# A change to a kernel

A Trainium2 kernel in raw Bass. Each change is traced through the code before it is run; then its result is given, and at the end why.

## The inputs

From the reference program:

~~~python
D_MODEL = 1024
BATCH = 1
SEQ = 1024
DEPTH = 1
MEM_LEN = 256
EPS = 1e-6
CONV_WIDTH = 3
A_WIDTH = D_MODEL // 2
HEAD_DIM = 64
ATTN_WIDTH = D_MODEL // 2
N_Q_HEADS = ATTN_WIDTH // HEAD_DIM
N_KV_HEADS = N_Q_HEADS // 4
KV_WIDTH = N_KV_HEADS * HEAD_DIM
WINDOW = 128
BLOCK = 128
ROPE_THETA = 500000.0
ROT_DIM = HEAD_DIM // 4
MEM_HEADS = 4
MEM_HEAD_DIM = D_MODEL // 8
MEM_WIDTH = MEM_HEADS * MEM_HEAD_DIM
N_BRANCHES = 3
IN_SIZES = (A_WIDTH, A_WIDTH, A_WIDTH, A_WIDTH,
            ATTN_WIDTH, KV_WIDTH, KV_WIDTH, ATTN_WIDTH,
            MEM_WIDTH, MEM_WIDTH,
            N_BRANCHES * D_MODEL)
IN_WIDTH = sum(IN_SIZES)
kernel_name = "hybrid_gated_conv_swa_memxattn_block"
_drawn_inputs = setup_inputs
def setup_inputs(seed: int = 0) -> dict:
    key = jax.random.key(seed)
    ks = jax.random.split(key, 14)
    f32 = jnp.float32
    nrm = lambda k, shape, fan_in: jax.random.normal(k, shape, f32) * (fan_in ** -0.5)
    gain = lambda k, shape: 1.0 + 0.05 * jax.random.normal(k, shape, f32)
    return {
        "x": jax.random.normal(ks[0], (BATCH, SEQ, D_MODEL), f32),
        "mem": jax.random.normal(ks[1], (BATCH, MEM_LEN, D_MODEL), f32),
        "g_pre": gain(ks[2], (DEPTH, D_MODEL)),
        "w_in": nrm(ks[3], (DEPTH, D_MODEL, IN_WIDTH), D_MODEL),
        "w_conv": nrm(ks[4], (DEPTH, CONV_WIDTH, A_WIDTH), CONV_WIDTH),
        "attn_sink": 0.5 * jax.random.normal(ks[5], (DEPTH, N_Q_HEADS), f32),
        "g_mem": gain(ks[6], (DEPTH, D_MODEL)),
        "w_mem_kv": nrm(ks[7], (DEPTH, D_MODEL, 2 * MEM_WIDTH), D_MODEL),
        "w_up_a": nrm(ks[8], (DEPTH, A_WIDTH, D_MODEL), A_WIDTH),
        "w_up_b": nrm(ks[9], (DEPTH, ATTN_WIDTH, D_MODEL), ATTN_WIDTH),
        "w_up_m": nrm(ks[10], (DEPTH, MEM_WIDTH, D_MODEL), MEM_WIDTH),
        "w_out": nrm(ks[11], (DEPTH, D_MODEL, D_MODEL), D_MODEL),
        "g_post": gain(ks[12], (DEPTH, D_MODEL)),
    }
def setup_inputs(seed=0):
    import zlib
    import numpy as np
    out = dict(_drawn_inputs(seed))
    spreads = {}
    factors = {'attn_sink': 64.0, 'g_mem': 8.0, 'w_up_b': 5.012}
    for name, (base, spread) in spreads.items():
        noise = np.random.default_rng([zlib.crc32(name.encode()), seed]).standard_normal(out[name].shape)
        drawn = base * np.exp(spread * noise) if base else spread * noise
        out[name] = __import__('jax').numpy.asarray(drawn.astype(out[name].dtype))
    for name, factor in factors.items():
        out[name] = (out[name] * factor).astype(out[name].dtype)
    return out
~~~

## The kernel

This version passes the check below. Parts that the changes do not touch are left out, as marked.

~~~python
from contextlib import ExitStack, contextmanager
import numpy as np
import concourse.bass as bass
from concourse import mybir
P = 128
D = 1024
SEQ = 1024
KC = D // P
NB = SEQ // P
HALF = 512
AW = D // 2
AC = AW // P
HEAD = 64
GROUP = 4
HEADS = 8
MEM = 256
MHEADS = 4
WIN = 3 * P
EPS = 1e-6
ROPE_THETA = 500000.0
ROT = HEAD // 4
F32 = mybir.dt.float32
F32R = mybir.dt.float32r
ALU = mybir.AluOpType
ACT = mybir.ActivationFunctionType
AX = mybir.AxisListType
T_QKV = 0
T_CONV = T_QKV + 2 + AC
T_MA = T_CONV + 4 * AC
T_ZB = T_MA + 2 * KC
T_MQ = T_ZB + AC
T_MEM = T_MQ + AC
T_MB = T_MEM + 2 * MHEADS
T_ZM = T_MB + 2 * KC
T_MM = T_ZM + AC
T_OUT = T_MM + 2 * KC
# ... lines 37 to 42 left out
def await_count(eng, sem, count):
    if not (isinstance(count, int) and count == 0):
        eng.wait_ge(sem, count)
class Chain:
    def __init__(self, eng, sem):
        self.eng, self.sem, self.base, self.inside, self.turn = eng, sem, 0, 0, None
    def link(self, ins):
        self.inside += 1
        ins.then_inc(self.sem, 1)
        at = self.base + self.inside
        if self.turn is not None:
            i, first, per = self.turn
            at = (i - first) * per + at if first else i * per + at
        self.eng.wait_ge(self.sem, at)
    @contextmanager
    def loop(self, first, end, per):
        self.base, self.inside = self.base + self.inside, 0
        with self.eng.Fori(first, end) as i:
            self.turn = (i, first, per)
            yield i
        assert self.inside == per, (self.inside, per)
        self.base, self.inside, self.turn = self.base + per * (end - first), 0, None
def hybrid_layer(nc, x, mem, w8, wup, wmem, wout, g_pre, g_mem, g_post, w_conv, sink,
                 cos, sin, mask, ident_in, out):
    ctx = ExitStack()
    with ctx:
        def sb(name, shape, dt=F32):
            return ctx.enter_context(nc.sbuf_tensor(name, shape, dt))
        def psum(name, shape):
            return ctx.enter_context(nc.psum_tensor(name, shape, F32))
        def sem(name):
            return ctx.enter_context(nc.semaphore(name))
# ... lines 75 to 79 left out
        raw = sb("raw", [P, 2, D])
        w_hi = sb("w_hi", [P, 2, D], F32R)
        w_lo = sb("w_lo", [P, 2, D], F32R)
        with nc.sbuf_tensor("area_a", [P, AREA_A], F32) as area_a:
# ... lines 84 to 91 left out
        st = sb("st", [P, 12, 8])
# ... lines 93 to 108 left out
        rot_t = area_m[:, ROT0:ROT0 + SEQ]
        vT = area_m[:, VT0:VT0 + SEQ]
        mkT = area_a[:, MK0:MK0 + MHEADS * MEM].rearrange("p (h m) -> p h m", h=MHEADS)
        mv = area_a[:, MV0:MV0 + 2 * AW].rearrange("p (b d) -> p b d", b=2)
        memx = area_a[:, MX0:MX0 + 2 * D].rearrange("p (b d) -> p b d", b=2)
        mn_hi = area_r[:, MNH0:MNH0 + KC * MEM].rearrange("p (k m) -> p k m", k=KC)
        mn_lo = area_r[:, MNL0:MNL0 + KC * MEM].rearrange("p (k m) -> p k m", k=KC)
        mprobs = area_a[:, MP0:MP0 + MHEADS * MEM].rearrange("p (h m) -> p h m", h=MHEADS)
        mprobsT = area_a[:, MPT0:MPT0 + 2 * MHEADS * P].rearrange("p (b h q) -> p b h q", b=2, h=MHEADS)
        mqz = area_a[:, MQZ0:MQZ0 + MHEADS * P].rearrange("p (h q) -> p h q", h=MHEADS)
        wout_raw = area_a[:, 0:KC * D]
        gpostb = area_a[:, GP0:GP0 + D]
        tout = area_a[:, TO0:TO0 + 2 * D].rearrange("p (b d) -> p b d", b=2)
        wo_hi = h_hi[:, :, :].rearrange("p k s -> p (k s)")
        wo_lo = h_lo[:, :, :].rearrange("p k s -> p (k s)")
        mb_hi = w_hi[:, :, :].rearrange("p b d -> p (b d)")
        mb_lo = w_lo[:, :, :].rearrange("p b d -> p (b d)")
        pm = psum("pm", [P, 2, SEQ])
        sa = psum("sa", [P, 3, HALF])
        pv = psum("pv", [P, HALF])
        x_landed = [sem(f"x_landed{b}") for b in range(NB)]
        ident_landed = sem("ident_landed")
        small_landed = sem("small_landed")
        st_cleared = sem("st_cleared")
        rope_landed = sem("rope_landed")
# ... lines 134 to 138 left out
        stored = [sem(f"stored{p}") for p in range(2)]
# ... lines 140 to 143 left out
        tile_done = sem("tile_done")
        up_half_done = sem("up_half_done")
        drained = [sem(f"drained{p}") for p in range(2)]
        swapped, roped = sem("swapped"), sem("roped")
        v_turned, v_made = sem("v_turned"), sem("v_made")
        sig_made, y_made, y_hi_made, y_ready = sem("sig_made"), sem("y_made"), sem("y_hi_made"), sem("y_ready")
        q_staged, v_staged = sem("q_staged"), sem("v_staged")
        scored, masked, nm_ready, exped = sem("scored"), sem("masked"), sem("nm_ready"), sem("exped")
        p_ready, turned, pt_act, pt_dve = sem("p_ready"), sem("turned"), sem("pt_act"), sem("pt_dve")
        pv_done, o_taken = sem("pv_done"), sem("o_taken")
        memx_ready, mem_turned, mn_made = sem("memx_ready"), sem("mem_turned"), sem("mn_made")
        mq_staged, mscored, mnm_ready, mexped = sem("mq_staged"), sem("mscored"), sem("mnm_ready"), sem("mexped")
        mp_ready, mturned, merged_done = sem("mp_ready"), sem("mturned"), sem("merged_done")
        wo_hi_made, wo_lo_made = sem("wo_hi_made"), sem("wo_lo_made")
        mb_hi_made, mb_lo_made = sem("mb_hi_made"), sem("mb_lo_made")
        sq_made, out_var, out_root, out_ready = sem("sq_made"), sem("out_var"), sem("out_root"), sem("out_ready")
        act_chain, dve_chain = sem("act_chain"), sem("dve_chain")
        block = ctx.enter_context(nc.Block())
        @block.sync
        def _(sp):
            for b in range(NB):
                sp.dma_start(area_m[:, b * D:(b + 1) * D], x[b * P:(b + 1) * P, :]).then_inc(x_landed[b], 16)
                if b == 1:
                    sp.dma_start(ident[:, :], ident_in).then_inc(ident_landed, 16)
                    sp.dma_start(gpre[:, :], g_pre).then_inc(ident_landed, 16)
                if b == 5:
                    sp.dma_start(raw[:, 0, :], w8[0]).then_inc(raw_landed[0], 16)
            sp.dma_start(raw[:, 1, :], w8[1]).then_inc(raw_landed[1], 16)
            for dst, src in ((gmem[:, :], g_mem), (wconv[:, :, :], w_conv), (sinkb[:, :], sink), (maskb[:, :], mask)):
                sp.dma_start(dst, src).then_inc(small_landed, 16)
# ... lines 174 to 176 left out
            with sp.Fori(1, T_MA // 2) as i:
                for p in range(2):
                    sp.wait_ge(lo_made, 2 * i + (p - 1))
                    sp.dma_start(raw[:, p, :], w8[2 * i + p]).then_inc(raw_landed[p], 16)
            def merge_loads(sp, i, t0, w8_0, up0):
                sp.wait_ge(lo_made, 2 * i + (t0 - 1))
                sp.dma_start(raw[:, 0, :], w8[i + w8_0]).then_inc(raw_landed[0], 16)
                sp.wait_ge(lo_made, 2 * i + t0)
                sp.dma_start(raw[:, 1, 0:AW], wup[i + up0]).then_inc(raw_landed[1], 16)
            with sp.Fori(0, KC) as i:
                merge_loads(sp, i, T_MA, T_MA, 0)
            n8 = T_MA + KC
            with sp.Fori(0, AC) as i:
                for p in range(2):
                    sp.wait_ge(lo_made, 2 * i + (T_ZB + p - 1))
                    sp.dma_start(raw[:, p, :], w8[2 * i + (n8 + p)]).then_inc(raw_landed[p], 16)
            n8 += 2 * AC
            sp.wait_ge(pv_done, 2 * NB)
            for b in range(2):
                sp.dma_start(memx[:, b, :], mem[b * P:(b + 1) * P, :]).then_inc(mem_landed, 16)
            with sp.Fori(0, MHEADS) as i:
                for p in range(2):
                    sp.wait_ge(lo_made, 2 * i + (T_MEM + p - 1))
                    sp.dma_start(raw[:, p, :], wmem[2 * i + p]).then_inc(raw_landed[p], 16)
            with sp.Fori(0, KC) as i:
                merge_loads(sp, i, T_MB, n8, KC)
            n8 += KC
            with sp.Fori(0, AC // 2) as i:
                for p in range(2):
                    sp.wait_ge(lo_made, 2 * i + (T_ZM + p - 1))
                    sp.dma_start(raw[:, p, :], w8[2 * i + (n8 + p)]).then_inc(raw_landed[p], 16)
            n8 += AC
            with sp.Fori(0, KC) as i:
                merge_loads(sp, i, T_MM, n8, 2 * KC)
            sp.wait_ge(y_ready, 3 * AC)
            for n in range(2):
                sp.dma_start(wout_raw[:, n * KC * HALF:(n + 1) * KC * HALF], wout[n]).then_inc(wout_landed[n], 16)
            sp.dma_start(gpostb, g_post).then_inc(gpost_landed, 16)
            sp.wait_ge(lo_made, T_OUT)
            for p in range(2):
                sp.dma_start(raw[:, p, :], x[p * P:(p + 1) * P, :]).then_inc(xres_landed[p], 16)
            with sp.Fori(0, NB // 2 - 1) as i:
                for p in range(2):
                    sp.wait_ge(out_ready, 2 * i + (p + 1))
                    sp.dma_start(out[bass.ds((2 * i + p) * P, P), :], tout[:, p, :]).then_inc(stored[p], 16)
                    sp.dma_start(raw[:, p, :], x[bass.ds((2 * i + (p + 2)) * P, P), :]).then_inc(xres_landed[p], 16)
            for b in range(NB - 2, NB):
                sp.wait_ge(out_ready, b + 1)
                sp.dma_start(out[b * P:(b + 1) * P, :], tout[:, b % 2, :]).then_inc(stored[b % 2], 16)
            for p in range(2):
                sp.wait_ge(stored[p], 16 * (NB // 2))
        @block.gpsimd
        def _(pool):
            def low_part(p, nth, width=D):
                pool.wait_ge(hi_made, nth)
                nc.gpsimd.tensor_tensor(w_lo[:, p, 0:width], raw[:, p, 0:width], w_hi[:, p, 0:width].bitcast(F32),
                                        ALU.subtract).then_inc(lo_made, 1)
            low_part(0, 1)
            pool.wait_ge(x_turned, 8)
            nc.gpsimd.memset(q_swap, 0.0).then_inc(rope_landed, 16)
            low_part(1, 2)
            for t0, end, width in ((2, T_MA, D), (T_MA, T_ZB, AW), (T_ZB, T_MEM, D),
                                   (T_MB + 2, T_ZM, AW), (T_ZM, T_MM, D), (T_MM, T_OUT, AW)):
                if t0 == T_MB + 2:
                    pool.wait_ge(lo_made, t0)
                with pool.Fori(t0 // 2, end // 2) as i:
                    low_part(0, 2 * i + 1)
                    low_part(1, 2 * i + 2, width)
        @block.tensor
        def _(pe):
            def product(t_half, p, chunks, src_hi, src_lo, nth, first=0, last=None, ready=None):
                last = 2 * chunks if last is None else last
                if first == 0:
                    await_count(pe, drained[p], t_half)
                for step in range(first, last):
                    half, k = divmod(step, chunks)
# ... lines 253 to 262 left out
                    if step == 2 * chunks - 1:
                        mm.then_inc(tile_done, 1)
                    elif k == chunks - 1 and chunks == AC:
                        mm.then_inc(up_half_done, 1)
            def from_h(i, t0, q=0, first=0, last=None, ready=None):
                product((t0 + q) // 2 + i, q % 2, KC, h_hi, h_lo, 2 * i + (t0 + q + 1),
                        first, last, ready)
            def from_y(i, t0, first=0, last=None):
                product(t0 // 2 + i, 1, AC, y_hi, y_lo, 2 * i + (t0 + 2), first, last)
            spare = [sa[:, 0, :], sa[:, 1, :], sa[:, 2, :], pv[:, :]]
            def turn_x(n):
                half, k = divmod(n, KC)
                if k == 0:
                    pe.wait_ge(xs_made, 2 * half + 2)
                if n >= 4:
                    pe.wait_ge(h_made, n - 3)
                for b in range(4):
                    src = area_m[:, (4 * half + b) * D + k * P:(4 * half + b) * D + (k + 1) * P]
                    mm = pe.transpose(spare[n % 4][:, b * P:(b + 1) * P], src, ident[:, :])
                mm.then_inc(x_turned, 1)
            def turn_then_wait(step):
                if step % KC == 0:
                    for n in range(step, step + 4):
                        turn_x(n)
                elif step % KC <= 4:
                    turn_x(step + 3)
                pe.wait_ge(h_made, step + 1)
# ... lines 290 to 300 left out
            def conv_tile(j, q):
                product(2 * j + (T_CONV + q) // 2, q % 2, KC, h_hi, h_lo, 4 * j + (T_CONV + q + 1))
# ... lines 303 to 305 left out
            def scores(i, g, window):
                if g == 0:
                    pe.wait_ge(q_staged, i + 1)
                for h in range(GROUP):
                    b = h % 2
                    if h < 2:
                        await_count(pe, pt_dve, 2 * i + g)
                        await_count(pe, pt_act, 4 * i + 2 * g)
                        pe.wait_ge(v_made, 2)
                    else:
                        pe.wait_ge(masked, 8 * i + (4 * g + h - 1))
                    pe.matmul(sa[:, b, 0:WIN], qz[:, g, h, :], window, start=True, stop=True).then_inc(scored, 1)
            def turn_probs(i, g):
                pe.wait_ge(p_ready, 2 * i + (g + 1))
                for j, bank in enumerate((2, 0, 1)):
                    for h in range(GROUP):
                        mm = pe.transpose(sa[:, bank, h * P:(h + 1) * P], probs[:, h, j * P:(j + 1) * P], ident[:, :])
                    mm.then_inc(turned, 1)
            def values(i, g):
                if g == 0:
                    pe.wait_ge(v_staged, i + 1)
                    await_count(pe, o_taken, i)
                for j in range(3):
                    if j == 1:
                        pe.wait_ge(pt_dve, 2 * i + (g + 1))
                    else:
                        pe.wait_ge(pt_act, 4 * i + (2 * g + 1 + j // 2))
                    mm = pe.matmul(pv[:, :], vwin[:, j, g, :], probsT[:, j, :, :].rearrange("p h q -> p (h q)"),
                                   start=(g == 0 and j == 0), stop=(g == 1 and j == 2))
                mm.then_inc(pv_done, 1)
# ... lines 336 to 375 left out
            for n in range(MHEADS):
# ... lines 377 to 379 left out
                for which, (w, m) in enumerate(parts):
                    if which == 2:
                        pe.wait_ge(lo_made, t + 1)
                    for k in range(KC):
                        mm = pe.matmul(pm[:, p, 0:MEM], w[:, p, k * P:(k + 1) * P], m[:, k, :],
                                       start=(which == 0 and k == 0), stop=(which == 2 and k == KC - 1))
                mm.then_inc(tile_done, 1)
            pe.wait_ge(drained[1], (T_MEM + MHEADS) // 2)
            for n in range(MHEADS):
                p, t = n % 2, T_MEM + MHEADS + n
                pe.wait_ge(hi_made, t + 1)
                for which, (w, m) in enumerate(parts):
                    if which == 2:
                        pe.wait_ge(lo_made, t + 1)
                    for kk in range(2):
                        for b in range(2):
# ... lines 396 to 399 left out
                            if n < MHEADS - 1 and which == 0 and kk == 0 and b == 0:
                                mm.then_inc(drained[p], 1)
                mm.then_inc(tile_done, 1)
            with pe.Fori(0, KC) as i:
                from_h(i, T_MB, 0, 0, 3)
                pe.wait_ge(mq_staged, i + 1)
                pe.wait_ge(drained[1], (T_MEM + 8) // 2)
                for b in range(2):
                    pe.wait_ge(*((pt_act, i + 4 * NB), (pt_dve, i + 2 * NB))[b])
                    for h in range(2 * b, 2 * b + 2):
                        mm = pe.matmul(sa[:, b, (h % 2) * MEM:(h % 2 + 1) * MEM], mqz[:, h, :], mkT[:, h, :],
                                       start=True, stop=True)
                    mm.then_inc(mscored, 1)
                from_h(i, T_MB, 0, 3)
                pe.wait_ge(mp_ready, i + 1)
                for b in range(2):
                    for h in range(MHEADS):
                        mm = pe.transpose(sa[:, b, h * P:(h + 1) * P], mprobs[:, h, b * P:(b + 1) * P], ident[:, :])
                    mm.then_inc(mturned, 1)
                pe.wait_ge(y_ready, 2 * AC)
                from_y(i, T_MB, 0, 6)
# ... lines 421 to 423 left out
                for h in range(MHEADS):
                    for b in range(2):
                        mm = pe.matmul(pv[:, h * P:(h + 1) * P], mv[:, b, h * P:(h + 1) * P], mprobsT[:, b, h, :],
                                       start=(b == 0), stop=(b == 1))
                mm.then_inc(pv_done, 1)
                from_y(i, T_MB, 6)
            with pe.Fori(0, AC // 2) as i:
                for q in range(2):
                    from_h(i, T_ZM, q)
            with pe.Fori(0, KC) as i:
                from_h(i, T_MM)
                pe.wait_ge(y_ready, 3 * AC)
                from_y(i, T_MM)
            def out_block(i, p, first=False):
                b_no = 2 * i + p
                pe.wait_ge(drained[p], T_OUT // 2 + i)
                pe.wait_ge(mb_hi_made, b_no + 2)
                pe.wait_ge(mb_lo_made, b_no + 2)
                for half in range(2):
                    for k in range(KC):
                        if first:
                            pe.wait_ge(wo_lo_made, half * KC + k + 1)
                        n = half * KC + k
                        hi = mb_hi[:, (p * KC + k) * P:(p * KC + k + 1) * P]
                        lo = mb_lo[:, (p * KC + k) * P:(p * KC + k + 1) * P]
                        dst = pm[:, p, half * HALF:(half + 1) * HALF]
                        pe.matmul(dst, hi, wo_hi[:, n * HALF:(n + 1) * HALF], start=(k == 0), stop=False)
                        pe.matmul(dst, lo, wo_hi[:, n * HALF:(n + 1) * HALF], start=False, stop=False)
                        mm = pe.matmul(dst, hi, wo_lo[:, n * HALF:(n + 1) * HALF], start=False, stop=(k == KC - 1))
                mm.then_inc(tile_done, 1)
            out_block(0, 0, first=True)
            out_block(0, 1)
            with pe.Fori(1, NB // 2) as i:
                for p in range(2):
                    out_block(i, p)
        @block.scalar
        def _(act):
            def split_next(p, t_half, nth):
                act.wait_ge(raw_landed[p], 16 * t_half + 16)
                nc.scalar.activation(w_hi[:, p, :], raw[:, p, :], ACT.Copy).then_inc(hi_made, 1)
            def after_tile(t0, per, i, p):
                act.wait_ge(tile_done, per * i + (t0 + 1))
                split_next(p, (per // 2) * i + (t0 + 2) // 2, per * i + (t0 + 3))
            act.wait_ge(st_cleared, 1)
            nc.scalar.activation(st[:, 11, 0:1], st[:, 10, 0:1], ACT.Sqrt)
            def high_of_h(n):
                half, k = divmod(n, KC)
                bank = [sa[:, 0, :], sa[:, 1, :], sa[:, 2, :], pv[:, :]][n % 4]
                act.wait_ge(x_turned, n + 1)
                nc.scalar.activation(h_hi[:, k, half * HALF:(half + 1) * HALF], bank, ACT.Identity,
                                     scale=gpre[:, k:k + 1]).then_inc(h_hi_made, 1)
            def square_sum(b):
                act.wait_ge(x_landed[b], 16)
                nc.scalar.activation(area_a[:, b * D:(b + 1) * D], area_m[:, b * D:(b + 1) * D],
                                     ACT.Square, accum_out=st[:, 0, b:b + 1]).then_inc(ssq_act, 1)
            def roots(pair):
                cols = slice(2 * pair, 2 * pair + 2)
                act.wait_ge(var_made, pair + 1)
                nc.scalar.activation(st[:, 2, cols], st[:, 1, cols], ACT.Sqrt).then_inc(root_made, 1)
            for b in range(5):
                square_sum(b)
# ... lines 485 to 502 left out
            for q in range(2 + AC):
                p = q % 2
                act.wait_ge(tile_done, q + 1)
                if q == 1:
                    nc.scalar.copy(vT, pm[:, 1, :]).then_inc(drained[1], 1)
                else:
                    n = q if q == 0 else q - 1
# ... lines 510 to 527 left out
            def conv_tiles(j):
                act.wait_ge(tile_done, 4 * j + (T_CONV + 1))
                act.wait_ge(drained[1], 2 * j + T_CONV // 2)
                nc.scalar.copy(conv_c, pm[:, 0, :]).then_inc(drained[0], 1)
                split_next(0, 2 * j + (T_CONV + 2) // 2, 4 * j + (T_CONV + 3))
                after_tile(T_CONV + 1, 4, j, 1)
                after_tile(T_CONV + 2, 4, j, 0)
            def conv_z(j):
                act.wait_ge(tile_done, 4 * j + (T_CONV + 4))
                act.wait_ge(drained[1], 2 * j + (T_CONV // 2 + 1))
                nc.scalar.activation(sig, pm[:, 1, :], ACT.Sigmoid).then_inc(sig_made, 1)
                split_next(1, 2 * j + (T_CONV + 5) // 2, 4 * j + (T_CONV + 6))
                act.wait_ge(y_made, j + 1)
                nc.scalar.activation(y_hi[:, j, :], sig, ACT.Copy).then_inc(y_hi_made, 1)
# ... lines 542 to 544 left out
            def exps(i, g):
                act.wait_ge(nm_ready, 2 * i + (g + 1))
                nc.scalar.activation(st[:, 4, 4:8], st[:, 4, 0:4], ACT.Exp)
                for h in range(GROUP):
                    ins = nc.scalar.activation(probs[:, h, :], probs[:, h, :], ACT.Exp,
                                               bias=st[:, 3, h:h + 1], accum_out=st[:, 5, h:h + 1])
                ins.then_inc(exped, 1)
            def take_probs(i, g):
                await_count(act, pv_done, 2 * i + g)
                for n, (j, bank) in enumerate(((0, 2), (2, 1))):
                    act.wait_ge(turned, 6 * i + (3 * g + j + 1))
                    nc.scalar.copy(probsT[:, j, :, :],
                                   sa[:, bank, :].rearrange("p (h q) -> p h q", h=GROUP)).then_inc(pt_act, 1)
            def merge_a(i):
                take_probs(i, 0)
                exps(i, 1)
                act.wait_ge(tile_done, 2 * i + (T_MA + 1))
                act.wait_ge(drained[1], i + T_MA // 2)
                nc.scalar.activation(sig, pm[:, 0, :], ACT.Sigmoid).then_inc(drained[0], 1)
                split_next(0, i + (T_MA + 2) // 2, 2 * i + (T_MA + 3))
                take_probs(i, 1)
                act.wait_ge(tile_done, 2 * i + (T_MA + 2))
                split_next(1, i + (T_MA + 2) // 2, 2 * i + (T_MA + 4))
# ... lines 568 to 575 left out
            def gated(i, q, t0, n0):
                p = q
                act.wait_ge(tile_done, 2 * i + (t0 + q + 1))
                act.wait_ge(y_ready, 2 * i + (n0 + q))
                nc.scalar.activation(sig, pm[:, p, :], ACT.Sigmoid).then_inc(sig_made, 1)
                split_next(p, i + (t0 + q + 2) // 2, 2 * i + (t0 + q + 3))
                act.wait_ge(y_made, 2 * i + (n0 + q + 1))
                nc.scalar.activation(y_hi[:, 2 * i + q, :], sig, ACT.Copy).then_inc(y_hi_made, 1)
# ... lines 584 to 591 left out
            for n in range(2 * MHEADS):
                p, t = n % 2, T_MEM + n
                act.wait_ge(tile_done, t + 1)
                if n < MHEADS:
                    nc.scalar.copy(mkT[:, n, :], pm[:, p, 0:MEM]).then_inc(drained[p], 1)
                elif n == 2 * MHEADS - 1:
                    nc.scalar.copy(mv, pm[:, 1, :].rearrange("p (b d) -> p b d", b=2)).then_inc(drained[1], 1)
                split_next(p, (t + 2) // 2, t + 3)
            act.wait_ge(y_ready, 2 * AC)
            with act.Fori(0, KC) as i:
# ... lines 602 to 606 left out
                ins.then_inc(mexped, 1)
                act.wait_ge(tile_done, 2 * i + (T_MB + 1))
                nc.scalar.activation(sig, pm[:, 0, :], ACT.Sigmoid).then_inc(drained[0], 1)
                split_next(0, i + (T_MB + 2) // 2, 2 * i + (T_MB + 3))
                act.wait_ge(mturned, 2 * i + 1)
                act.wait_ge(pv_done, i + 2 * NB)
                nc.scalar.copy(mprobsT[:, 0, :, :],
                               sa[:, 0, :].rearrange("p (h q) -> p h q", h=MHEADS)).then_inc(pt_act, 1)
                act.wait_ge(tile_done, 2 * i + (T_MB + 2))
                split_next(1, i + (T_MB + 2) // 2, 2 * i + (T_MB + 4))
            act.wait_ge(merged_done, KC)
            with act.Fori(0, AC // 2) as i:
                for q in range(2):
                    gated(i, q, T_ZM, 2 * AC)
            def gate_m(i, more):
                act.wait_ge(tile_done, 2 * i + (T_MM + 1))
                act.wait_ge(merged_done, i + KC)
                nc.scalar.activation(sig, pm[:, 0, :], ACT.Sigmoid).then_inc(drained[0], 1)
                if more:
                    split_next(0, i + (T_MM + 2) // 2, 2 * i + (T_MM + 3))
                    act.wait_ge(tile_done, 2 * i + (T_MM + 2))
                    split_next(1, i + (T_MM + 2) // 2, 2 * i + (T_MM + 4))
            act.wait_ge(y_ready, 3 * AC)
# ... lines 630 to 632 left out
            def wout_high(steps):
                for n in steps:
                    act.wait_ge(wout_landed[n // KC], 16)
                    nc.scalar.activation(wo_hi[:, n * HALF:(n + 1) * HALF], wout_raw[:, n * HALF:(n + 1) * HALF],
                                         ACT.Copy).then_inc(wo_hi_made, 1)
            def merged_high(p, at, k0=0, k1=KC):
                dst = mb_hi[:, (p * KC + k0) * P:(p * KC + k1) * P].rearrange("p (k q) -> p k q", k=k1 - k0)
                nc.scalar.activation(dst, merged[:, k0:k1, at], ACT.Copy).then_inc(mb_hi_made, 1)
            merged_high(0, slice(0, P), 0, KC - 1)
            wout_high(range(2))
            act.wait_ge(merged_done, 2 * KC)
            merged_high(0, slice(0, P), KC - 1)
            wout_high(range(2, 2 * KC))
            act.wait_ge(tile_done, T_OUT)
            merged_high(1, slice(P, 2 * P))
            def out_block(i, p, more):
                act.wait_ge(tile_done, 2 * i + (T_OUT + p + 1))
                await_count(act, stored[p], 16 * i)
                nc.scalar.activation(tout[:, p, :], pm[:, p, :], ACT.Square,
                                     accum_out=st[:, 6, p:p + 1]).then_inc(sq_made, 1)
                if more:
                    merged_high(p, bass.ds((2 * i + (p + 2)) * P, P))
                act.wait_ge(out_var, 2 * i + (p + 1))
                nc.scalar.activation(st[:, 8, p:p + 1], st[:, 7, p:p + 1], ACT.Sqrt).then_inc(out_root, 1)
            for p in range(2):
                out_block(0, p, True)
            with act.Fori(1, NB // 2 - 1) as i:
                for p in range(2):
                    out_block(i, p, True)
            for p in range(2):
                out_block(NB // 2 - 1, p, False)
        @block.vector
        def _(dve):
            chain = Chain(dve, dve_chain)
            link = chain.link
            def inv_root(var, root, r, t):
                link(nc.vector.reciprocal(r, root))
                link(nc.vector.tensor_tensor(t, r, r, ALU.mult))
                link(nc.vector.tensor_tensor(t, t, var, ALU.mult))
                link(nc.vector.tensor_scalar(t, t, -0.5, 1.5, ALU.mult, ALU.add))
                link(nc.vector.tensor_tensor(r, r, t, ALU.mult))
            nc.vector.memset(st[:, :, :], 0.0).then_inc(st_cleared, 1)
            dve.wait_ge(st_cleared, 1)
            def scale_pair(pair):
                cols = slice(2 * pair, 2 * pair + 2)
                dve.wait_ge(ssq_act, 2 * pair + 2)
                nc.vector.tensor_scalar(st[:, 1, cols], st[:, 0, cols], 1.0 / D, EPS, ALU.mult,
                                        ALU.add).then_inc(var_made, 1)
                dve.wait_ge(var_made, pair + 1)
                dve.wait_ge(root_made, pair + 1)
                inv_root(st[:, 1, cols], st[:, 2, cols], st[:, 9, cols], st[:, 10, cols])
                for b in range(2 * pair, 2 * pair + 2):
                    ins = nc.vector.tensor_scalar(area_m[:, b * D:(b + 1) * D], area_m[:, b * D:(b + 1) * D],
                                                  st[:, 9, b:b + 1], None, ALU.mult)
                ins.then_inc(xs_made, 1)
# ... lines 688 to 703 left out
            for n in range(1 + AC):
                dst = kT if n == 0 else qT[:, n - 1, :]
                dve.wait_ge(drained[0 if n == 0 else (n + 1) % 2], 1 if n == 0 else (n + 1) // 2 + 1)
                link(nc.vector.tensor_tensor(dst, q_raw, cosb, ALU.mult))
                dve.wait_ge(swapped, 64 * (n + 1))
                link(nc.vector.tensor_tensor(rot_t, q_swap, sinb, ALU.mult))
                nc.vector.tensor_tensor(dst, dst, rot_t, ALU.add).then_inc(roped, 1)
            dve.wait_ge(small_landed, 64)
            nc.vector.memset(conv_cu[:, 0:1], 0.0)
            link(nc.vector.memset(conv_cu[:, SEQ + 1:SEQ + 2], 0.0))
            def tap_weight(j, tap):
                return wconv[:, tap, j:j + 1] if isinstance(j, int) else wconv[:, tap, bass.ds(j, 1)]
            def conv_tiles(j):
                dve.wait_ge(tile_done, 4 * j + (T_CONV + 2))
                dve.wait_ge(drained[0], 2 * j + (T_CONV // 2 + 1))
                nc.vector.tensor_tensor(conv_cu[:, 1:SEQ + 1], pm[:, 1, :], conv_c, ALU.mult).then_inc(drained[1], 1)
                dve.wait_ge(drained[1], 2 * j + (T_CONV // 2 + 1))
                link(nc.vector.tensor_scalar(conv_t, conv_cu[:, 0:SEQ], tap_weight(j, 0), None, ALU.mult))
                for tap in (1, 2):
                    link(nc.vector.scalar_tensor_tensor(out=conv_t, in0=conv_cu[:, tap:tap + SEQ],
                                                        scalar=tap_weight(j, tap), in1=conv_t,
                                                        op0=ALU.mult, op1=ALU.add))
                dve.wait_ge(tile_done, 4 * j + (T_CONV + 3))
                nc.vector.tensor_tensor(conv_t, pm[:, 0, :], conv_t, ALU.mult).then_inc(drained[0], 1)
            def conv_z(j):
                dve.wait_ge(sig_made, j + 1)
                dve.wait_ge(drained[0], 2 * j + (T_CONV // 2 + 2))
                nc.vector.tensor_tensor(sig, pm[:, 1, :], sig, ALU.mult).then_inc(drained[1], 1)
                dve.wait_ge(drained[1], 2 * j + (T_CONV // 2 + 2))
                nc.vector.tensor_tensor(sig, conv_t, sig, ALU.mult).then_inc(y_made, 1)
                dve.wait_ge(y_hi_made, j + 1)
                nc.vector.tensor_tensor(y_lo[:, j, :], sig, y_hi[:, j, :].bitcast(F32),
                                        ALU.subtract).then_inc(y_ready, 1)
                dve.wait_ge(y_ready, j + 1)
# ... lines 738 to 744 left out
            def stage_q(at):
                link(nc.vector.tensor_copy(qz[0:HEAD, 0, :, :], qT[0:HEAD, :, at]))
                nc.vector.tensor_copy(qz[HEAD:P, 1, :, :], qT[HEAD:P, :, at]).then_inc(q_staged, 1)
# ... lines 748 to 760 left out
            def softmax_tail(i, g):
                dve.wait_ge(exped, 2 * i + (g + 1))
                link(nc.vector.tensor_tensor(st[:, 5, 4:8], st[:, 5, 0:4], st[:, 4, 4:8], ALU.add))
                link(nc.vector.reciprocal(st[:, 6, 0:4], st[:, 5, 4:8]))
                for h in range(GROUP):
                    ins = nc.vector.tensor_scalar(probs[:, h, :], probs[:, h, :], st[:, 6, h:h + 1], None, ALU.mult)
                ins.then_inc(p_ready, 1)
            def take_probs(i, g):
                dve.wait_ge(turned, 6 * i + (3 * g + 2))
                await_count(dve, pv_done, 2 * i + g)
                nc.vector.tensor_copy(probsT[:, 1, :, :],
                                      sa[:, 0, :].rearrange("p (h q) -> p h q", h=GROUP)).then_inc(pt_dve, 1)
            def take_output(i, at):
                dve.wait_ge(pv_done, 2 * i + 2)
                nc.vector.tensor_copy(qT[:, :, at], pv[:, :].rearrange("p (c q) -> p c q", c=AC)).then_inc(o_taken, 1)
            def merge_a(i, window, mask_at, before, after):
                if before is not None:
                    take_output(i - 1, before)
                link(nc.vector.tensor_copy(vwin[:, :, 0, 0:HEAD], vtok[:, window, 0:HEAD]))
                nc.vector.tensor_copy(vwin[:, :, 1, HEAD:P], vtok[:, window, HEAD:P]).then_inc(v_staged, 1)
                softmax_tail(i, 0)
                take_probs(i, 0)
                softmax_head(i, 1, mask_at)
                softmax_tail(i, 1)
                if after is not None:
                    stage_q(after)
                take_probs(i, 1)
            def gate_up_a(i):
                dve.wait_ge(tile_done, 2 * i + (T_MA + 2))
                dve.wait_ge(drained[0], i + (T_MA // 2 + 1))
                at = i if isinstance(i, int) else bass.ds(i, 1)
                nc.vector.tensor_tensor(merged[:, at, :], sig, pm[:, 1, :], ALU.mult).then_inc(drained[1], 1)
            LINKS_A = 10
# ... lines 794 to 809 left out
            def gated(i, q, t0, n0):
                p = q
                dve.wait_ge(sig_made, 2 * i + (n0 + q + 1))
                nc.vector.tensor_tensor(sig, pm[:, p, :], sig, ALU.mult).then_inc(drained[p], 1)
                dve.wait_ge(drained[p], i + ((t0 + q) // 2 + 1))
                at = bass.ds(2 * i + q, 1)
                nc.vector.tensor_tensor(sig, qT[:, at, :], sig, ALU.mult).then_inc(y_made, 1)
                dve.wait_ge(y_hi_made, 2 * i + (n0 + q + 1))
                nc.vector.tensor_tensor(y_lo[:, at, :], sig, y_hi[:, at, :].bitcast(F32),
                                        ALU.subtract).then_inc(y_ready, 1)
                dve.wait_ge(y_ready, 2 * i + (n0 + q + 1))
# ... lines 821 to 835 left out
            def take_mq(q):
                dve.wait_ge(tile_done, T_MQ + q + 1)
                nc.vector.tensor_copy(qT[:, q, :], pm[:, q % 2, :]).then_inc(drained[q % 2], 1)
# ... lines 839 to 850 left out
            def memory_low(n):
                width = AW if n == T_MB + 1 - T_MEM else D
                dve.wait_ge(lo_made, T_MEM + n)
                dve.wait_ge(hi_made, T_MEM + n + 1)
                nc.vector.tensor_tensor(w_lo[:, n % 2, 0:width], raw[:, n % 2, 0:width],
                                        w_hi[:, n % 2, 0:width].bitcast(F32), ALU.subtract).then_inc(lo_made, 1)
# ... lines 857 to 864 left out
            def stage_mq(at):
                nc.vector.tensor_copy(mqz, qT[:, :, at]).then_inc(mq_staged, 1)
            def merge_in(i, t0, n0):
                dve.wait_ge(tile_done, 2 * i + (t0 + 2))
                dve.wait_ge(drained[0], i + (t0 // 2 + 1))
                nc.vector.tensor_tensor(sig, sig, pm[:, 1, :], ALU.mult).then_inc(drained[1], 1)
                dve.wait_ge(drained[1], i + (t0 // 2 + 1))
                at = i if isinstance(i, int) else bass.ds(i, 1)
                nc.vector.tensor_tensor(merged[:, at, :], merged[:, at, :], sig, ALU.add).then_inc(merged_done, 1)
# ... lines 874 to 894 left out
            LINKS_B = 3
# ... lines 896 to 907 left out
            def wout_low(steps):
                for n in steps:
                    dve.wait_ge(wo_hi_made, n + 1)
                    nc.vector.tensor_tensor(wo_lo[:, n * HALF:(n + 1) * HALF], wout_raw[:, n * HALF:(n + 1) * HALF],
                                            wo_hi[:, n * HALF:(n + 1) * HALF].bitcast(F32),
                                            ALU.subtract).then_inc(wo_lo_made, 1)
            def merged_low(p, at, nth, k0=0, k1=KC):
                cols = slice((p * KC + k0) * P, (p * KC + k1) * P)
                dve.wait_ge(mb_hi_made, nth)
                nc.vector.tensor_tensor(mb_lo[:, cols].rearrange("p (k q) -> p k q", k=k1 - k0), merged[:, k0:k1, at],
                                        mb_hi[:, cols].bitcast(F32).rearrange("p (k q) -> p k q", k=k1 - k0),
                                        ALU.subtract).then_inc(mb_lo_made, 1)
            def last_merge(half):
                cols = slice(half * HALF, (half + 1) * HALF)
                if half == 0:
                    dve.wait_ge(up_half_done, 3 * KC)
                    link(nc.vector.tensor_tensor(sig[:, cols], sig[:, cols], pm[:, 1, cols], ALU.mult))
                else:
                    dve.wait_ge(tile_done, T_OUT)
                    nc.vector.tensor_tensor(sig[:, cols], sig[:, cols], pm[:, 1, cols], ALU.mult).then_inc(drained[1], 1)
                    dve.wait_ge(drained[1], T_OUT // 2)
                nc.vector.tensor_tensor(merged[:, KC - 1, cols], merged[:, KC - 1, cols], sig[:, cols],
                                        ALU.add).then_inc(merged_done, 1)
            dve.wait_ge(drained[0], T_OUT // 2)
            merged_low(0, slice(0, P), 1, 0, KC - 1)
            last_merge(0)
            wout_low(range(1))
            merged_low(0, slice(0, P), 2, KC - 1)
            wout_low(range(1, KC))
            last_merge(1)
            wout_low(range(KC, 2 * KC))
            merged_low(1, slice(P, 2 * P), 3)
            dve.wait_ge(gpost_landed, 16)
            def out_block(i, p, more):
                dve.wait_ge(sq_made, 2 * i + (p + 1))
                var, root, r, t = (st[:, n, p:p + 1] for n in (7, 8, 9, 10))
                nc.vector.tensor_scalar(var, st[:, 6, p:p + 1], 1.0 / D, EPS, ALU.mult, ALU.add).then_inc(out_var, 1)
                dve.wait_ge(out_var, 2 * i + (p + 1))
                if more:
                    merged_low(p, bass.ds((2 * i + (p + 2)) * P, P), 2 * i + (p + 4))
                dve.wait_ge(out_root, 2 * i + (p + 1))
                inv_root(var, root, r, t)
                nc.vector.scalar_tensor_tensor(out=tout[:, p, :], in0=pm[:, p, :], scalar=r, in1=gpostb,
                                               op0=ALU.mult, op1=ALU.mult).then_inc(drained[p], 1)
                dve.wait_ge(drained[p], i + (T_OUT // 2 + 1))
                dve.wait_ge(xres_landed[p], 16 * i + 16)
                nc.vector.tensor_tensor(tout[:, p, :], tout[:, p, :], raw[:, p, :], ALU.add).then_inc(out_ready, 1)
            with chain.loop(0, NB // 2 - 1, 10) as i:
                for p in range(2):
                    out_block(i, p, True)
            for p in range(2):
                out_block(NB // 2 - 1, p, False)
def _units(np_, w, order):
    rows = w.shape[0]
    u = w.reshape(rows // P, P, w.shape[1] // P, P)[:, :, order, :]
    return np_.ascontiguousarray(u.transpose(2, 1, 0, 3)).reshape(len(order), P, rows)
def _tables():
    half = ROT // 2
    inv = np.power(np.float64(ROPE_THETA), -np.arange(half) * (2.0 / ROT)).astype(np.float32)
    ang = (np.arange(SEQ, dtype=np.float32)[None, :] * inv[:, None]).astype(np.float64)
    cos, sin = np.ones((P, SEQ), np.float32), np.zeros((P, SEQ), np.float32)
    for row in (0, HEAD):
        cos[row:row + half] = cos[row + half:row + ROT] = np.cos(ang)
        sin[row:row + half], sin[row + half:row + ROT] = -np.sin(ang), np.sin(ang)
# ... lines 972 to 976 left out
    return cos, sin, strip, np.eye(P, dtype=np.float32)
def kernel(x, mem, g_pre, w_in, w_conv, attn_sink, g_mem, w_mem_kv, w_up_a, w_up_b, w_up_m, w_out, g_post):
# ... lines 979 to 985 left out
    cols = [np.arange(b_k, b_k + P), np.arange(b_v, b_v + P), b_q + pair]
# ... lines 987 to 1000 left out
    def columns(g):
        return np.ascontiguousarray(np.asarray(g)[0].reshape(-1, P).T)
# ... lines 1003 to 1011 left out
    ins = [nc.dram_tensor(f"in_{n}", a.shape, F32, kind="ExternalInput").ap() for n, a in arrays.items()]
    out = nc.dram_tensor("out_0", (SEQ, D), F32, kind="ExternalOutput").ap()
# ... lines 1014 to 1017 left out
~~~

## The check

Each version is built for the chip and then run in the instruction-level simulator with its race detector on. The run must end, and the outputs must be finite and agree with the reference within bounds. A version can fail by a data race, a semaphore race, a deadlock, NaN or inf, wrong values, a read of memory that it has not written, or a refusal by the build. The simulator fills memory that was never written with NaN and refuses most reads of bytes that still belong to an earlier tile. The race detector takes semaphore waits and drains, with what follows from them, as order. Queue order serves between TensorE's matmuls and transposes, except in the row-tile case below; on another engine it does not order a compute instruction's write after an earlier compute instruction's read, whatever the distance. It also counts as data races, when nothing orders them, two engines on one PSUM bank and 32-partition quadrant, reads included; two matmuls from different row tiles of one tiling mode into one bank and quadrant; and two Pool instructions in which different Q7 cores both read or both write the same 16 partitions, the cores being counted from each operand's start partition. A wait on an engine's compute instruction covers its earlier compute instructions. Most reads of SBUF or PSUM bytes last written under another tensor's name are refused, padding included.

## Change 1, to the kernel above

~~~diff
--- before.py
+++ after.py
@@ -118,6 +118,7 @@
         mqz = area_a[:, MQZ0:MQZ0 + MHEADS * P].rearrange("p (h q) -> p h q", h=MHEADS)
         wout_raw = area_a[:, 0:KC * D]
         gpostb = area_a[:, GP0:GP0 + D]
+        squares = area_a[:, 0:2 * D].rearrange("p (b d) -> p b d", b=2)
         tout = area_a[:, TO0:TO0 + 2 * D].rearrange("p (b d) -> p b d", b=2)
         wo_hi = h_hi[:, :, :].rearrange("p k s -> p (k s)")
         wo_lo = h_lo[:, :, :].rearrange("p k s -> p (k s)")
@@ -156,6 +157,7 @@
         mp_ready, mturned, merged_done = sem("mp_ready"), sem("mturned"), sem("merged_done")
         wo_hi_made, wo_lo_made = sem("wo_hi_made"), sem("wo_lo_made")
         mb_hi_made, mb_lo_made = sem("mb_hi_made"), sem("mb_lo_made")
+        out_half_done = sem("out_half_done")
         sq_made, out_var, out_root, out_ready = sem("sq_made"), sem("out_var"), sem("out_root"), sem("out_ready")
         act_chain, dve_chain = sem("act_chain"), sem("dve_chain")
         block = ctx.enter_context(nc.Block())
@@ -220,11 +222,14 @@
                     sp.wait_ge(out_ready, 2 * i + (p + 1))
                     sp.dma_start(out[bass.ds((2 * i + p) * P, P), :], tout[:, p, :]).then_inc(stored[p], 16)
                     sp.dma_start(raw[:, p, :], x[bass.ds((2 * i + (p + 2)) * P, P), :]).then_inc(xres_landed[p], 16)
-            for b in range(NB - 2, NB):
-                sp.wait_ge(out_ready, b + 1)
-                sp.dma_start(out[b * P:(b + 1) * P, :], tout[:, b % 2, :]).then_inc(stored[b % 2], 16)
-            for p in range(2):
-                sp.wait_ge(stored[p], 16 * (NB // 2))
+            sp.wait_ge(out_ready, NB - 1)
+            sp.dma_start(out[SEQ - 2 * P:SEQ - P, :], tout[:, 0, :]).then_inc(stored[0], 16)
+            for half in range(2):
+                sp.wait_ge(out_ready, NB + half)
+                cols = slice(half * HALF, (half + 1) * HALF)
+                sp.dma_start(out[SEQ - P:SEQ, cols], tout[:, 1, cols]).then_inc(stored[1], 16)
+            sp.wait_ge(stored[0], 16 * (NB // 2))
+            sp.wait_ge(stored[1], 16 * (NB // 2 + 1))
         @block.gpsimd
         def _(pool):
             def low_part(p, nth, width=D):
@@ -434,9 +439,11 @@
                 from_h(i, T_MM)
                 pe.wait_ge(y_ready, 3 * AC)
                 from_y(i, T_MM)
-            def out_block(i, p, first=False):
+            def out_block(i, p, first=False, last=False):
                 b_no = 2 * i + p
                 pe.wait_ge(drained[p], T_OUT // 2 + i)
+                if not (isinstance(i, int) and i == 0):
+                    pe.wait_ge(sq_made, 2 * i + (p - 1))
                 pe.wait_ge(mb_hi_made, b_no + 2)
                 pe.wait_ge(mb_lo_made, b_no + 2)
                 for half in range(2):
@@ -450,12 +457,16 @@
                         pe.matmul(dst, hi, wo_hi[:, n * HALF:(n + 1) * HALF], start=(k == 0), stop=False)
                         pe.matmul(dst, lo, wo_hi[:, n * HALF:(n + 1) * HALF], start=False, stop=False)
                         mm = pe.matmul(dst, hi, wo_lo[:, n * HALF:(n + 1) * HALF], start=False, stop=(k == KC - 1))
+                    if half == 0 and last:
+                        mm.then_inc(out_half_done, 1)
                 mm.then_inc(tile_done, 1)
             out_block(0, 0, first=True)
             out_block(0, 1)
-            with pe.Fori(1, NB // 2) as i:
+            with pe.Fori(1, NB // 2 - 1) as i:
                 for p in range(2):
                     out_block(i, p)
+            out_block(NB // 2 - 1, 0)
+            out_block(NB // 2 - 1, 1, last=True)
         @block.scalar
         def _(act):
             def split_next(p, t_half, nth):
@@ -645,11 +656,18 @@
             wout_high(range(2, 2 * KC))
             act.wait_ge(tile_done, T_OUT)
             merged_high(1, slice(P, 2 * P))
-            def out_block(i, p, more):
-                act.wait_ge(tile_done, 2 * i + (T_OUT + p + 1))
-                await_count(act, stored[p], 16 * i)
-                nc.scalar.activation(tout[:, p, :], pm[:, p, :], ACT.Square,
-                                     accum_out=st[:, 6, p:p + 1]).then_inc(sq_made, 1)
+            def out_block(i, p, more, last=False):
+                if last:
+                    act.wait_ge(out_half_done, 1)
+                    nc.scalar.activation(squares[:, p, 0:HALF], pm[:, p, 0:HALF], ACT.Square,
+                                         accum_out=st[:, 6, 2:3]).then_inc(sq_made, 1)
+                    act.wait_ge(tile_done, T_OUT + NB)
+                    nc.scalar.activation(squares[:, p, HALF:D], pm[:, p, HALF:D], ACT.Square,
+                                         accum_out=st[:, 6, 3:4]).then_inc(sq_made, 1)
+                else:
+                    act.wait_ge(tile_done, 2 * i + (T_OUT + p + 1))
+                    nc.scalar.activation(squares[:, p, :], pm[:, p, :], ACT.Square,
+                                         accum_out=st[:, 6, p:p + 1]).then_inc(sq_made, 1)
                 if more:
                     merged_high(p, bass.ds((2 * i + (p + 2)) * P, P))
                 act.wait_ge(out_var, 2 * i + (p + 1))
@@ -659,8 +677,8 @@
             with act.Fori(1, NB // 2 - 1) as i:
                 for p in range(2):
                     out_block(i, p, True)
-            for p in range(2):
-                out_block(NB // 2 - 1, p, False)
+            out_block(NB // 2 - 1, 0, False)
+            out_block(NB // 2 - 1, 1, False, last=True)
         @block.vector
         def _(dve):
             chain = Chain(dve, dve_chain)
@@ -938,25 +956,40 @@
             wout_low(range(KC, 2 * KC))
             merged_low(1, slice(P, 2 * P), 3)
             dve.wait_ge(gpost_landed, 16)
-            def out_block(i, p, more):
-                dve.wait_ge(sq_made, 2 * i + (p + 1))
+            def out_block(i, p, more, last=False):
+                halves = [slice(0, HALF), slice(HALF, D)] if last else [slice(0, D)]
+                await_count(dve, stored[p], 16 * i)
+                if last:
+                    dve.wait_ge(out_half_done, 1)
+                    link(nc.vector.tensor_tensor(tout[:, p, 0:HALF], pm[:, p, 0:HALF], gpostb[:, 0:HALF], ALU.mult))
+                dve.wait_ge(tile_done, 2 * i + (T_OUT + p + 1))
+                nc.vector.tensor_tensor(tout[:, p, halves[-1]], pm[:, p, halves[-1]], gpostb[:, halves[-1]],
+                                        ALU.mult).then_inc(drained[p], 1)
                 var, root, r, t = (st[:, n, p:p + 1] for n in (7, 8, 9, 10))
-                nc.vector.tensor_scalar(var, st[:, 6, p:p + 1], 1.0 / D, EPS, ALU.mult, ALU.add).then_inc(out_var, 1)
+                total = st[:, 6, p:p + 1]
+                if last:
+                    dve.wait_ge(sq_made, NB + 1)
+                    link(nc.vector.tensor_tensor(total, st[:, 6, 2:3], st[:, 6, 3:4], ALU.add))
+                else:
+                    dve.wait_ge(sq_made, 2 * i + (p + 1))
+                nc.vector.tensor_scalar(var, total, 1.0 / D, EPS, ALU.mult, ALU.add).then_inc(out_var, 1)
                 dve.wait_ge(out_var, 2 * i + (p + 1))
                 if more:
                     merged_low(p, bass.ds((2 * i + (p + 2)) * P, P), 2 * i + (p + 4))
                 dve.wait_ge(out_root, 2 * i + (p + 1))
                 inv_root(var, root, r, t)
-                nc.vector.scalar_tensor_tensor(out=tout[:, p, :], in0=pm[:, p, :], scalar=r, in1=gpostb,
-                                               op0=ALU.mult, op1=ALU.mult).then_inc(drained[p], 1)
                 dve.wait_ge(drained[p], i + (T_OUT // 2 + 1))
                 dve.wait_ge(xres_landed[p], 16 * i + 16)
-                nc.vector.tensor_tensor(tout[:, p, :], tout[:, p, :], raw[:, p, :], ALU.add).then_inc(out_ready, 1)
-            with chain.loop(0, NB // 2 - 1, 10) as i:
+                for cols in halves:
+                    nc.vector.scalar_tensor_tensor(out=tout[:, p, cols], in0=tout[:, p, cols], scalar=r,
+                                                   in1=raw[:, p, cols], op0=ALU.mult, op1=ALU.add).then_inc(out_ready, 1)
+            for p in range(2):
+                out_block(0, p, True)
+            with chain.loop(1, NB // 2 - 1, 10) as i:
                 for p in range(2):
                     out_block(i, p, True)
-            for p in range(2):
-                out_block(NB // 2 - 1, p, False)
+            out_block(NB // 2 - 1, 0, False)
+            out_block(NB // 2 - 1, 1, False, last=True)
 def _units(np_, w, order):
     rows = w.shape[0]
     u = w.reshape(rows // P, P, w.shape[1] // P, P)[:, :, order, :]
~~~

### Trace

1. The diff, hunk by hunk.
 - New view `squares = area_a[:, 0:2 * D]`, overlying the first columns of `wout_raw`.
 - New semaphore `out_half_done`.
 - SP: the last two stores become three, waiting on `out_ready` 7, 8 and 9; the final `stored[1]` wait becomes 16 * 5.
 - PE `out_block`: a new `sq_made` wait, an increment of `out_half_done` after half 0 of the last block, and a loop shortened to 1..2 with block 3 unrolled.
 - ACT `out_block`: Square writes `squares` instead of `tout`; the `stored[p]` wait goes; the last block makes two half squares into `st[:, 6, 2:3]` and `st[:, 6, 3:4]`.
 - ACT: the last two calls are unrolled.
 - DVE `out_block`: the `pm` read moves to the front as `tout = pm * gpostb`, behind `tile_done`; the tail becomes a `scalar_tensor_tensor` from `tout` and `raw`; block 0 is unrolled and the chain loop runs from 1.

2. Does `squares` overwrite `wout_raw` while it is still needed? The first write is ACT block 0, behind `tile_done >= T_OUT + 1`. PE increments that at the end of `out_block(0, 0, first=True)`, which waited `wo_lo_made >= half * KC + k + 1`, finally 16. DVE's sixteenth `wout_low` is then complete, and it waited on `wo_hi_made` 16, so ACT's reads are complete too. Closed. Where `TO0` and `GP0` lie is not printed, so overlap of `squares` with `tout` cannot be decided. `gpostb` is loaded while `wout_raw` is live.

3. Are the rewrites of `squares[:, p, :]` ordered on ACT? Block b ends with a wait on `out_var >= b + 1`. DVE increments that after waiting on `sq_made >= b + 1`, so block b's Square is complete before block b + 2 issues its own. The two halves of the last block cover columns 0..511 and 512..1023 and are disjoint.

4. The counts of `sq_made`: blocks 0..6 bring it to 7, and the last block to 8 and 9. DVE waits 1..7, then `NB + 1` = 9. PE waits `2 * i + (p - 1)`: block 2 waits 1, block 5 waits 4, block 7 waits 6, each the square of block b - 2, which used the same half of `pm`. Only ACT increments it. These counts agree.

5. The counts of `drained[p]`: one increment per block, on the only or the last multiply out of `pm`. PE block 2i + p waits `T_OUT // 2 + i`, and DVE's tail waits one more. For block 7 that is `T_OUT // 2 + 3` before PE writes and `T_OUT // 2 + 4` in the tail. In the last block the first half multiply is a `link`, which is waited for. PE cannot overwrite `pm` before both readers are done: `drained` covers DVE and `sq_made` covers ACT.

6. Who reads `pm[:, p, :]` when a block's matmuls end? ACT, first trip:
 `act.wait_ge(tile_done, 2 * i + (T_OUT + p + 1))`, then
 `nc.scalar.activation(squares[:, p, :], pm[:, p, :], ACT.Square, ...)`.
 DVE:
 `dve.wait_ge(tile_done, 2 * i + (T_OUT + p + 1))`, then
 `nc.vector.tensor_tensor(tout[:, p, halves[-1]], pm[:, p, halves[-1]], gpostb[:, halves[-1]], ALU.mult)`.
 Both wait for the same value, `T_OUT + 1` for block 0. `pm` is `[P, 2, SEQ]` in F32, so p = 0 takes 4096 bytes per partition, two banks, over all four quadrants. Does anything order one read after the other?

7. From ACT to DVE: the removed line was `dve.wait_ge(sq_made, 2 * i + (p + 1))` at the head of DVE's block. It stood before every DVE instruction of the block, and so before the old `pm` read. It now follows the multiply, in the `else` branch before `var`. What DVE still waits for ahead of the multiply is `gpost_landed`, `mb_hi_made` 3 in `merged_low(1, ...)`, `stored[p]` (skipped for i = 0) and `tile_done`. `merged_high(1, slice(P, 2 * P))` comes before ACT's Square in program order, so `mb_hi_made` 3 says nothing about the Square. No path leads from block 0's Square to DVE's multiply.

8. From DVE to ACT: before the Square of block 0, ACT waits only for `tile_done`. That count depends on PE, which depends on `drained[0] >= T_OUT // 2`, `mb_lo_made` and `wo_lo_made`, all of them earlier DVE work. The new multiply raises `drained[0]` to `T_OUT // 2 + 1`, which ACT does not wait for. No path leads this way either.

9. A middle trip, block 4 (i = 2, p = 0): DVE waits `stored[0] >= 32` and `tile_done >= T_OUT + 5`; ACT waits `tile_done >= T_OUT + 5`. The store covers block 2 only. The same pair of reads is unordered. In the last block, both engines take half 0 behind `out_half_done >= 1` and half 1 behind `tile_done >= T_OUT + 8`, so the pair recurs per bank.

10. Do two reads count? The check names two engines on one PSUM bank and 32-partition quadrant, reads included. The Trainium skill's PSUM page says the same of the chip: a ScalarE read with a VectorE read in one bank and quadrant raised the collision error on every run, and colliding readers mostly get wrong data. The pair is unordered in each of the eight blocks.

11. The remaining places. `out_half_done` rises once and is waited on at 1 by ACT and DVE; half 0 of `pm[:, 1]` is another bank than half 1, which PE is then writing, so those reads do not meet the matmuls. `out_ready` goes 1..7, then 8 and 9 for the halves, matching SP's 7, 8 and 9. `stored[1]` ends at 80, as waited. The chain loop: two unrolled blocks give 10 links ahead of it, then `(i - 1) * 10` with `inside == 10` per trip; block 7's two extra links fall outside the loop. DVE's reuse of `tout` waits for `stored[p] >= 16 * i`, the store of the block before on that slot, and SP issues that store without needing the new block, so no cycle forms. `raw[:, p]` is reloaded only after `out_ready`.

12. The sum in the last block: `st[:, 6, 2:3]` and `st[:, 6, 3:4]` are written by ACT before `sq_made` 9, and `total` is linked before `var`. One PSUM tensor input for the multiply and none for the tail are legal on VectorE.

13. Weighing: counts, stores and buffer reuse close on the printed lines, apart from the unseen offsets. What remains is the removed order between ACT's Square and DVE's gain multiply on the same banks of `pm`, beginning with block 0 and present on every schedule as an unordered pair. The forecast is a data race of the PSUM bank kind.

Verdict before the run: it fails with a data race (chance of passing: 3 in 100).

### Result

The version failed with a data race.

~~~text
PsumBankConflict: PSUM bank conflict (core 0): Activation READ(pm) and the earlier DVE READ(pm) both use PSUM bank 0, partitions 0-31, and nothing orders them: the earlier instruction is DVE instruction #710 and engine Activation is only synchronized with DVE instructions through #708.
Prior Instruction I-4497 : DVE TensorTensor wait:S[tile_done]>=91 out=[dt.float32@area_a_set+9216:[[12288, 128], [1, 1024]]] in=[dt.float32@pm_set:[[2048, 128], [1, 1024]], dt.float32@area_a_set+8192:[[12288, 128], [1, 1024]]] op=AluOpType.mult  update:S[drained0]++1
Current Instruction I-3514 : ACT Activation wait:S[tile_done]>=91 out=[dt.float32@area_a_set:[[12288, 128], [1, 1024]], dt.float32@st_set+48:[[96, 128], [1, 1]]] in=[dt.float32@pm_set:[[2048, 128], [1, 1024]], 0, 1, 0] func=ActivationFunctionType.Square  update:S[sq_made]++1
~~~

## Trying a fix

Steps 6 to 8 found this fault: both instructions wait `tile_done` >= 91, which is `T_OUT + 1`, block 0. DVE #710 is the gain multiply, the Activation READ is the Square, and ACT's knowledge of DVE ends at #708. Steps 9 and 10 extend it to every block.

~~~diff
--- before.py
+++ after.py
@@ -962,6 +962,8 @@
                 if last:
                     dve.wait_ge(out_half_done, 1)
+                    dve.wait_ge(sq_made, NB)
                     link(nc.vector.tensor_tensor(tout[:, p, 0:HALF], pm[:, p, 0:HALF], gpostb[:, 0:HALF], ALU.mult))
                 dve.wait_ge(tile_done, 2 * i + (T_OUT + p + 1))
+                dve.wait_ge(sq_made, 2 * i + (p + (2 if last else 1)))
                 nc.vector.tensor_tensor(tout[:, p, halves[-1]], pm[:, p, halves[-1]], gpostb[:, halves[-1]],
                                         ALU.mult).then_inc(drained[p], 1)
@@ -969,8 +971,5 @@
                 total = st[:, 6, p:p + 1]
                 if last:
-                    dve.wait_ge(sq_made, NB + 1)
                     link(nc.vector.tensor_tensor(total, st[:, 6, 2:3], st[:, 6, 3:4], ALU.add))
-                else:
-                    dve.wait_ge(sq_made, 2 * i + (p + 1))
                 nc.vector.tensor_scalar(var, total, 1.0 / D, EPS, ALU.mult, ALU.add).then_inc(out_var, 1)
                 dve.wait_ge(out_var, 2 * i + (p + 1))
~~~

Each multiply now follows the Square on its banks: counts 1 to 7 for whole blocks, 8 and 9 for the last halves. ACT's Squares need no multiply of the same block, so no cycle forms. PE still waits for `drained` before rewriting `pm`. Reuse of `r` and `tout` is ordered through `out_ready` and `stored`. `squares` at offset 0 and `tout` at 9216 are disjoint. The remaining risk is an older user of `tout`'s bytes on an unprinted line. Chance of passing: 90 in 100.

The patched version passed the check.

The pass confirms that `sq_made` ahead of each multiply closes the bank conflict; no second fault showed. It was not run on a chip. The patch cures the fault. In blocks 0 to 6 the multiply and the Square are each one instruction over both banks of `pm`, so the patch orders the whole multiply after the whole Square; in the last block the order is kept bank by bank. PE's added `sq_made` wait is now redundant, since `drained[p]` already follows the Square.

## Why change 1 failed

The deciding rule is stated with the check: two engines on one PSUM bank and 32-partition quadrant conflict, reads included. In the kernel before the change the `sq_made` wait stood ahead of the `scalar_tensor_tensor` on `pm`.

A chip would be exposed too (not run): the Trainium skill's PSUM page reports ScalarE-read with VectorE-read collisions raising the error and mostly returning wrong data.

The trace in hindsight. Steps 6 to 8 decided it.

Step 8 is false at "all of them earlier DVE work": `drained[0]` is raised by ACT there, in `gate_m`, and only `mb_lo_made` and `wo_lo_made` are DVE's. The finding stands. Step 1 misnames "block 3 unrolled": by the numbering of the later steps the unrolled trip is `i` = 3, blocks 6 and 7, and block 3 stays in PE's loop. It misnames "block 0 is unrolled" on DVE in the same way: that trip is `i` = 0, blocks 0 and 1.

Step 9 is false at "The store covers block 2 only": `stored[0] >= 32` needs the stores of blocks 0 and 2, 16 each.

Step 2 left the offsets open because of unprinted lines. The message settles them: `gpostb` at 8192, `tout` at 9216, and `squares` from 0 through 2047, so none overlap. The patched version keeps these places.

To carry over. When a change moves a PSUM read ahead of a semaphore wait, list the other engines' reads and writes of that bank and quadrant and check that waits still order each of them against the moved read; a shared wait on the matmul's count does not order two readers.
